# A change to a kernel

A Trainium2 kernel in raw Bass. Each change is traced through the code before it is run; then its result is given, and at the end why.

## The inputs

From the reference program:

~~~python
D_MODEL = 1024
BATCH = 1
SEQ = 512
DEPTH = 1
DA_HEADS = 8
DA_DH = 64
DA_QK = DA_HEADS * 2 * DA_DH
DA_V = DA_HEADS * 2 * DA_DH
DA_QBLOCK = 128
ROPE_THETA = 10000.0
GDN_HEADS = 8
GDN_DK = 128
GDN_DV = 128
GDN_QK = GDN_HEADS * GDN_DK
GDN_VW = GDN_HEADS * GDN_DV
GDN_CONV_DIM = 2 * GDN_QK + GDN_VW
CONV_K = 5
GDN_CHUNK = 64
N_EXPERTS = 16
EXPERT_FF = 2048
CAP_FACTOR = 2
NORM_EPS = 1e-6
IN_WIDTH = 2 * DA_QK + DA_V + GDN_CONV_DIM + GDN_VW + 4 * GDN_HEADS + 2 * D_MODEL
CHUNK = 64
Q_BLOCK = 128
A_HEADS = 4
A_HEAD_DIM = 128
A_WIDTH = A_HEADS * A_HEAD_DIM
A_KV_RANK = 128
IDX_HEADS = 8
IDX_DIM = 64
TOPK_MAX = 256
B_HEADS = 4
B_KEY_DIM = 128
B_VAL_DIM = 128
B_WIDTH = B_HEADS * B_VAL_DIM
B_FORGET = B_HEADS * B_KEY_DIM
D_MIX = A_WIDTH + B_WIDTH
REL_BUCKETS = 32
REL_MAX_DIST = 256
DEEPNORM_ALPHA = (2.0 * DEPTH) ** 0.25
DEEPNORM_BETA = (8.0 * DEPTH) ** -0.25
LN_EPS = 1e-5
RMS_EPS = 1e-6
D_IN_PROJ = int(sum(n for _, n in _SPLITS))
def setup_inputs(seed=0):
    out = dict(first_inputs(seed))
    for name, value in second_inputs(seed + 1).items():
        if name != "x":
            out[name + "_2"] = value
    return out
def setup_inputs(seed=0):
    import zlib
    import numpy as np
    out = dict(_drawn_inputs(seed))
    spreads = {}
    factors = {'gdn_norm_w': 5.323,
     'lambda_q1': 5.717,
     'lambda_k1': 8.0,
     'subln_w': 4.576,
     'norm2_w': 4.173,
     'norm_f_w': 2.734,
     'w_uk_2': 3.175,
     'kv_norm_g_2': 8.0,
     'rel_bias_2': 8.0,
     'lb_logits_2': 4.594,
     'hgrn_norm_g_2': 5.81,
     'ln_b_2': 2.87}
    for name, (base, spread) in spreads.items():
        noise = np.random.default_rng([zlib.crc32(name.encode()), seed]).standard_normal(out[name].shape)
        drawn = base * np.exp(spread * noise) if base else spread * noise
        out[name] = __import__('jax').numpy.asarray(drawn.astype(out[name].dtype))
    for name, factor in factors.items():
        out[name] = (out[name] * factor).astype(out[name].dtype)
    return out
~~~

## The kernel

This version passes the check below. Parts that the changes do not touch are left out, as marked.

~~~python
import math
from contextlib import ExitStack
import numpy as np
import concourse.bass as bass
from concourse import mybir
F32 = mybir.dt.float32
ALU = mybir.AluOpType
ACT = mybir.ActivationFunctionType
AX = mybir.AxisListType.X
P = 128
S = 512
NT = S // P
D = 1024
KD = D // P
HEADS = 8
# ... lines 16 to 20 left out
CAP = 2 * S // NE
# ... lines 22 to 25 left out
LEVELS = [1, 2, 4, 8, 16, 32, 64]
NL = len(LEVELS)
TOPK = 128
BIG = 3.0e38
# ... lines 30 to 37 stand in the diff
T_COS = T_ROT + P
T_SIN = T_COS + S
T_BUCKET = T_SIN + S
T_ALL = T_BUCKET + REL
def shape_table():
    i, j = np.arange(P)[:, None], np.arange(P)[None, :]
    t = np.zeros((P, T_ALL), np.float32)
    t[:, T_ID:T_ID + P] = i == j
    t[:, T_ONE:T_ONE + P] = 1.0
    t[:, T_LE:T_LE + P] = i <= j
# ... lines 48 to 55 stand in the diff
        for m in range(32):
            rot[b + m + 32, b + m] = -1.0
            rot[b + m, b + m + 32] = 1.0
    t[:, T_ROT:T_ROT + P] = rot
    inv = np.float32(10000.0) ** (-np.arange(0, 64, 2, dtype=np.float32) / np.float32(64))
    ang = np.arange(S, dtype=np.float32)[None, :] * inv[np.arange(P) % 32][:, None]
    t[:, T_COS:T_COS + S] = np.cos(ang)
    t[:, T_SIN:T_SIN + S] = np.sin(ang)
    rel = np.arange(REL) - 511
    n = np.abs(rel)
    nf = np.maximum(n, 1).astype(np.float32)
    large = 8 + (np.log(nf / np.float32(8)) / np.float32(math.log(256 / 8)) * np.float32(8)).astype(np.int32)
    bucket = np.where(rel > 0, 16, 0) + np.where(n < 8, n, np.minimum(large, 15))
# ... lines 69 to 83 left out
def build(nc, io):
    ctx = ExitStack()
    counts = {}
    with ctx:
# ... lines 88 to 100 left out
            cleared.extend(spent)
            spent.clear()
# ... lines 103 to 109 stand in the diff
        HT = sb("HT", KD * S)
        SL = [sb(f"SL{i}", SLAB) for i in range(4)]
        R12 = sb("R12", 2 * SLAB)
        R = [None, R12[:, 0:SLAB], R12[:, SLAB:2 * SLAB]] + [sb(f"R{i}", SLAB) for i in range(3, 7)]
        wab_ = sb("wab", KD * 32)
        small = sb("small", 1100)
        x3 = X[:, :].rearrange("p (t d) -> p t d", t=NT)
        hT = HT[:, :].rearrange("p (k s) -> p k s", k=KD)
        at = [0]
        def take(n):
            at[0] += n
            assert at[0] <= 1100
            return small[:, at[0] - n:at[0]]
# ... lines 123 to 129 left out
        gg = take(64)
        beta = take(64)
        eG = take(64)
        G = take(64)
        nbeG = take(64)
        decs = take(64)
        gl = take(64)
# ... lines 137 to 145 left out
        def A():
# ... lines 147 to 170 left out
        rows = R[6]
# ... lines 172 to 174 left out
        with nc.Block() as block:
            @block.sync
            def _(sp):
                for t in range(NT):
                    sp.dma_start(x3[:, t, :], io["x"][0, t * P:(t + 1) * P, :]).then_inc(tile_in[t], 16)
                sp.dma_start(tab[:, :], io["table"][:, 0:T_KEEP]).then_inc(tab_in, 16)
# ... lines 181 to 185 left out
            def _(act):
                a = A()
                conv_rows = io["conv_w"][0].rearrange("t (c p) -> (t c) p", p=P)
                act.dma_start(rows[0:120, 0:P], conv_rows).then_inc(rows_in, 16)
                at_row = 0
                for name, n in (("norm1_w", 8), ("norm2_w", 8), ("subln_w", 1), ("gdn_norm_w", 1),
# ... lines 192 to 194 left out
                    act.dma_start(rows[at_row:at_row + n, P:2 * P], src).then_inc(rows_in, 16)
                    at_row += n
                for i, name in enumerate(("lambda_q1", "lambda_k1", "lambda_q2", "lambda_k2")):
                    act.dma_start(lamrow[:, i, :], io[name].to_broadcast([P, 64])).then_inc(bc_in, 16)
                for i, name in enumerate(("a_log_fwd", "a_log_bwd", "dt_bias_fwd", "dt_bias_bwd")):
                    act.dma_start(al[:, 8 * i:8 * i + 8], io[name].to_broadcast([P, 8])).then_inc(bc_in, 16)
# ... lines 201 to 232 left out
            def _(pe):
# ... lines 234 to 236 left out
                pe.transpose(PS[7][:, 0:30], rows[0:30, P:2 * P], ident[0:30, 0:30]).then_inc(vec_t, 1)
# ... lines 238 to 488 left out
        gk = R[2][:, :].rearrange("p (h s) -> p h s", h=HEADS)
# ... lines 490 to 499 left out
        FAR = [u for u in SEQ if u >= NEAR]
        AT = {u: n for n, u in enumerate(FAR)}
# ... lines 502 to 508 left out
        with nc.Block() as block:
            @block.tensor
            def _(pe):
# ... lines 512 to 542 left out
                for p in range(NC3 + 2):
                    if 1 <= p <= NC3 and SEQ[p - 1] in NTH:
                        sums(SEQ[p - 1])
                    if p == 2:
# ... lines 547 to 550 left out
                        pe.matmul(PS[7][:, 0:64], ones, gg, start=True, stop=True).then_inc(pre["cum_done"], 1)
# ... lines 552 to 598 left out
            def _(dve):
                v = V()
                tt, stt = nc.vector.tensor_tensor, nc.vector.scalar_tensor_tensor
                def convolve(p):
                    u = SEQ[p]
                    x_ = raw_of(u)
                    if u in AT:
                        dve.wait_ge(p3_done, AT[u] + 1)
                    if p >= 3:
                        if SEQ[p - 3] in NTH:
                            dve.wait_ge(qk_norm, NTH[SEQ[p - 3]] + 1)
                        else:
                            dve.wait_ge(tr3, AT[SEQ[p - 3]] + 1)
# ... lines 612 to 622 left out
                for p in range(NC3 + 1):
# ... lines 624 to 631 left out
                    if p == 0:
                        for d in range(2):
                            v(nc.vector.tensor_scalar(cut[d], (tri_le, tri_ge)[d], BIG, -BIG, ALU.mult, ALU.add))
                        dve.wait_ge(pre["sp_ready"], 1)
                        v(stt(sa, sa, 0.0, sb_, ALU.max, ALU.add))
                        v(nc.vector.tensor_scalar(beta, beta, 1.0, None, ALU.add))
                        v(nc.vector.reciprocal(beta, beta))
                        v(stt(v16(gg), v16(sa), -1.0, al[:, 0:16].unsqueeze(1).to_broadcast([P, NT, 16]),
                              ALU.mult, ALU.mult), pre["g_ready"])
                    if p == 2:
                        dve.wait_ge(pre["cum_done"], 1)
                        v(nc.vector.tensor_copy(G, PS[6][:, 0:64]))
                        v(tt(decs, PS[7][:, 0:64], G, ALU.subtract), pre["G_ready"])
                    if p == 4:
                        dve.wait_ge(pre["sp_ready"], 2)
                        v(stt(nbeG, eG, -1.0, beta, ALU.mult, ALU.mult), pre["pre_ready"])
# ... lines 648 to 650 left out
        names = ("AT", "A", "X", "PM", "RR", "BV", "XT0", "XT1", "QK0", "QK1", "QD0", "QD1")
        bufs = [dict(zip(names, places[d * len(names):])) for d in range(2)]
# ... lines 653 to 659 stand in the diff
        E4 = {n: sem("d_" + n) for n in names}
# ... lines 661 to 666 stand in the diff
        def chunk(s, d):
            return s if d == 0 else NT - 1 - s
        def each(n):
            s, hg = PAIRS[n]
            for d in range(2):
                B = bufs[d]
                yield 2 * n + d, d, chunk(s, d), [hg * 4 + i for i in range(4)], B, {k: B[k + str(n % 2)] for k in ("XT", "QK", "QD")}
        def flat(ap):
            return ap.rearrange("p h n -> p (h n)")
        def bank(d, i):
            return PS[4 * d + i]
        def part(ps, i):
            return ps[:, i * P:(i + 1) * P]
        zs = R[5][:, :].rearrange("p (h s) -> p h s", h=HEADS)
        mT = R[6][:, :].rearrange("p (k s) -> p k s", k=KD)
        piece = [X[:, i * 1024:(i + 1) * 1024].rearrange("p (k n) -> p k n", k=KD) for i in range(2)]
# ... lines 683 to 686 left out
        piece_in = [sem(f"piece_in{i}") for i in range(2)]
        def extra(n, i):
# ... lines 689 to 695 stand in the diff
                for m, (kind, j) in enumerate(EXTRA):
                    if m >= 2:
# ... lines 698 to 704 left out
                sp.wait_ge(E4["BT_ready"], 2 * (NL - 2) * (len(PAIRS) - 1) + 2)
                load_slab(sp, 4, w_in[:, GATE_G:GATE_G + 512], 512)
# ... lines 707 to 724 stand in the diff
                    m = extra(n, i)
# ... lines 726 to 738 stand in the diff
                    m_.then_inc(E4["ex_done"], 1)
                def emptied(n, i):
                    m = extra(n, i)
                    if m is not None:
                        pe.wait_ge(E4["ex_out"], m + 1)
                        if EXTRA[m][0] != "attn":
                            pe.wait_ge(E4["ex_dve"], m + 1 - KD)
                def turn_A(n):
                    for q, d, c, heads, B, W in each(n):
                        pe.wait_ge(E4["A_ready"], q + 1)
                        for i in range(4):
# ... lines 750 to 794 stand in the diff
                def scan_v(n):
                    for q, d, c, heads, B, W in each(n):
                        pe.wait_ge(E4["rr_ready"], q + 1)
                        pe.wait_ge(E4["XL_ready"], q + 1)
                        for i in range(4):
                            m = pe.matmul(part(bank(d, 3), i), W["XT"][:, i, :], B["RR"][:, i, :], start=True, stop=True)
                        m.then_inc(E4["vn_done"], 1)
                def scan_o(n):
                    for q, d, c, heads, B, W in each(n):
                        pe.wait_ge(E4["vn_ready"], q + 1)
                        for i, h in enumerate(heads):
                            pe.matmul(part(bank(d, 3), i), B["RR"][:, i, :], W["QK"][:, i, :], start=True, stop=False)
                            m = pe.matmul(part(bank(d, 3), i), St[:, d * 8 + h, :], W["QD"][:, i, :], start=False, stop=True)
                        m.then_inc(E4["o_done"], 1)
                def scan_s(n):
                    for q, d, c, heads, B, W in each(n):
                        pe.wait_ge(E4["o_ready"], q + 1)
                        pe.wait_ge(E4["vs_ready"], q + 1)
# ... lines 813 to 822 stand in the diff
                    if inv:
                        turn_A(n)
                    if scan:
                        scan_v(n - 1)
                    more(n, 1)
# ... lines 828 to 839 stand in the diff
                nc.scalar.preload_act_table_set("exp_and_others")
                def copy_out(wait, n, dst, src, done):
                    act.wait_ge(wait, n)
                    a(nc.scalar.activation(flat(dst), src[:, :], ACT.Copy), done)
                def more(n, i):
                    m = extra(n, i)
                    if m is None:
                        return
                    kind, j = EXTRA[m]
                    act.wait_ge(E4["ex_done"], m + 1)
                    if kind == "attn":
                        a(nc.scalar.activation(mT[:, j, :], extra_bank(i)[:, :], ACT.Copy, scale=0.5), E4["ex_out"])
                    else:
                        if kind == "z":
                            act.wait_ge(E4["ex_dve"], j + 1)
# ... lines 855 to 878 stand in the diff
                    more(n, 1)
                    more(n, 2)
                    if n < len(PAIRS):
                        for l in range(1, NL):
                            evac_P(n, l)
            @block.gpsimd
# ... lines 885 to 907 stand in the diff
                    if n < len(PAIRS):
# ... lines 909 to 915 stand in the diff
                tt = nc.vector.tensor_tensor
                f4 = lambda ap: ap.rearrange("p (h n) -> p h n", h=4)
                def more(n, i):
                    m = extra(n, i)
                    if m is None or EXTRA[m][0] == "attn":
                        return
                    kind, j = EXTRA[m]
                    dve.wait_ge(E4["ex_out"], m + 1)
                    if kind == "gate":
# ... lines 925 to 980 stand in the diff
        spent.extend([proj_done, raw_ready, rot_done, rope_done, slab_used, va_evac, score_done, max_ready,
                      exp_done, pd_ready, pT_done, pT_ready, pv_done, oT_evac, rstd2, sq_ready, ss_done, norm_done,
# ... lines 983 to 1013 left out
        PER = 12
        DOWN = (0, 2, 1, 3)
# ... lines 1016 to 1021 left out
        def load2(eng, i):
            name, c0 = PROJ2[i]
            if name == "misc":
                dst = SL[i % 2][:, 0:KD * MISC].rearrange("p (k n) -> p k n", k=KD)
                for to, c, n in ((0, A_CKV, P), (P, A_IK, 64), (P + 64, A_IK, 64), (2 * P, A_IW, 8)):
                    eng.dma_start(dst[:, :, to:to + n], w2[:, c:c + n].rearrange("(k p) n -> p k n", p=P)).then_inc(slab_in[i % 2], 16)
# ... lines 1028 to 1032 left out
        def expert_slab(eng, r):
            x, part = r // PER, r % PER
            if part < 8:
                w, rows, f0 = (w_gate, w_up)[part // 4], 256, part % 4 * 256
            else:
                w, rows, f0 = w_down, 512, DOWN[part - 8] * 512
            src = w[x, f0:f0 + rows, :].rearrange("(p k) n -> p (k n)", p=P)
            eng.dma_start(RING[r % NR][:, :], src).then_inc(ring_in[r % NR], 16)
        with nc.Block() as block:
            @block.sync
            def _(sp):
# ... lines 1044 to 1049 left out
                for r in range(NE * PER):
                    if r == 0:
                        sp.wait_ge(p5, KD)
                    elif r == 2:
                        sp.wait_ge(p5, 2 * KD)
                        sp.dma_start(n2row, io["norm2_w"].to_broadcast([P, D])).then_inc(E6["n2"], 16)
# ... lines 1056 to 1067 left out
            def _(pe):
# ... lines 1069 to 1186 left out
                for q in range(NPAIR):
# ... lines 1188 to 1213 left out
                    for n in range(2 * NT):
# ... lines 1215 to 1217 left out
                        pe.matmul(OB[half][:, :], STc[:, t, :], YP[:, half * 512:(half + 1) * 512], start=True, stop=True)\
                          .then_inc(E7["o_done"], 1)
            @block.scalar
            def _(act):
# ... lines 1222 to 1249 left out
                def gathered(q, hf):
                    act.wait_ge(E7["xg"], 2 * q + hf + 1)
                    nc.scalar.activation(XC[q % 2][:, 4 * hf:4 * hf + 4, :], OB[hf][:, :].rearrange("p (k n) -> p k n", k=4),
                                         ACT.Copy).then_inc(E7["xc"], 1)
# ... lines 1254 to 1266 left out
            def _(dve):
# ... lines 1268 to 1312 left out
                for q in range(NPAIR):
                    for e in range(2):
# ... lines 1315 to 1322 left out
                        rows = slice(e * CAP, (e + 1) * CAP)
                        nc.vector.tensor_copy(YP[rows, 0:512], DB[0:CAP, :])
                        nc.vector.tensor_copy(YP[rows, 512:1024], DB[CAP:P, :]).then_inc(E7["y"], 1)
# ... lines 1326 to 1328 left out
                    for n in range(2 * NT):
                        t, half = n // 2, n % 2
                        xs = x3[:, t, half * 512:(half + 1) * 512]
                        dve.wait_ge(E7["o_done"], 8 * q + n + 1)
                        tt(xs, xs, OB[half][:, :], ALU.add).then_inc(E7["o_free"], 1)
        spent.extend([p5, gate5, merge5, m5, out5, *E4.values(), *E6.values(), *E7.values()])
        clear_spent()
# ... lines 1336 to 1342 stand in the diff
        with nc.Block() as block:
            @block.sync
            def _(sp):
                sp.dma_start(nfrow, io["norm_f_w"].unsqueeze(0).to_broadcast([P, D])).then_inc(E8["nf"], 16)
                sp.dma_start(kvrow, io["kv_norm_g_2"].to_broadcast([P, P])).then_inc(E8["misc"], 16)
                sp.dma_start(w_uk, io["w_uk_2"][0].rearrange("h d r -> d h r")).then_inc(E8["misc"], 16)
# ... lines 1349 to 1351 left out
            def _(act):
                a = A()
# ... lines 1354 to 1357 left out
                for k in range(KD):
                    act.wait_ge(E8["t_done"], k + 1)
                    a(nc.scalar.activation(hT[:, k, :], PS[k % 4][:, :], ACT.Copy), E8["t_evac"])
# ... lines 1361 to 1424 left out
        with nc.Block() as block:
# ... lines 1426 to 1446 left out
            def _(pool):
# ... lines 1448 to 1458 left out
                pool.wait_ge(E12["Q"], NL)
# ... lines 1460 to 1463 left out
            def _(pe):
# ... lines 1465 to 1499 left out
                def turn_keys():
                    pe.wait_ge(E12["kd"], 1)
                    pe.wait_ge(E12["sc"], S_AT[NL - 1] + 2)
# ... lines 1503 to 1508 left out
                def scan(c):
                    if c == 0:
                        pe.wait_ge(E12["te"], 4)
                        pe.wait_ge(E12["qe"], 1)
                        pe.wait_ge(E12["sc"], S_AT[NL] + 2)
# ... lines 1514 to 1540 left out
                def q_lat(h):
# ... lines 1542 to 1547 left out
                    pe.matmul(PS[5 - h % 2][:, :], w_uk[:, h, :], aqT[:, h, :], start=True, stop=True).then_inc(E9["ql"], 1)
# ... lines 1549 to 1590 left out
            def _(act):
# ... lines 1592 to 1602 left out
                for n, (i, name, j) in enumerate(UNITS):
# ... lines 1604 to 1644 left out
                    if n == LEVEL0 + NL:
                        act.wait_ge(E12["s"], S_AT[NL - 1] + 2)
                        a(cp(FB[0], bb, ACT.Exp), E12["e"])
                        a(cp(eL, c16(bb)[:, :, P - 1], ACT.Exp), E12["el"])
                        act.wait_ge(E12["diff"], NL + 1)
# ... lines 1650 to 1675 left out
            def _(dve):
# ... lines 1677 to 1702 left out
                def add(i):
# ... lines 1704 to 1737 left out
                def scan(c):
# ... lines 1739 to 1743 left out
                    for h in range(4):
                        ps = PS[4 + c % 2][:, h * P:(h + 1) * P]
                        sem_ = E12["S"] if h == 3 else None
                        if c == 0:
                            v(nc.vector.tensor_copy(Sb[:, h, :], ps), sem_)
                        else:
                            v(stt(Sb[:, h, :], Sb[:, h, :], eL[:, 4 * h + c:4 * h + c + 1], ps, ALU.mult, ALU.add), sem_)
# ... lines 1751 to 1889 left out
        E13 = {n: sem("l_" + n) for n in ("rows", "y", "x", "sum", "nm", "var", "out", "st")}
        with nc.Block() as block:
            @block.sync
            def _(sp):
                sp.dma_start(lgrow, io["ln_g_2"].to_broadcast([P, D])).then_inc(E13["rows"], 16)
                sp.dma_start(lbrow, io["ln_b_2"].to_broadcast([P, D])).then_inc(E13["rows"], 16)
# ... lines 1896 to 1920 left out
            def _(dve):
                v = V()
                dve.wait_ge(E13["rows"], 32)
# ... lines 1924 to 1952 left out
~~~

## The check

Each version is built for the chip and then run in the instruction-level simulator with its race detector on. The run must end, and the outputs must be finite and agree with the reference within bounds. A version can fail by a data race, a semaphore race, a deadlock, NaN or inf, wrong values, a read of memory that it has not written, or a refusal by the build. The simulator fills memory that was never written with NaN and refuses most reads of bytes that still belong to an earlier tile.

## Change 1, to the kernel above

~~~diff
--- before.py
+++ after.py
@@ -30,8 +30,8 @@
 STRUCK = 3.2e38
 ALPHA = 2.0 ** 0.25
 REL = 640
-T_ID, T_ONE, T_LE, T_GE, T_LOW = 0, 128, 256, 384, 512
-T_UP = T_LOW + NL * P
+T_ID, T_ONE, T_LE, T_GE, T_PACK = 0, 128, 256, 384, 512
+T_UP = T_PACK + 13 * 64
 T_IOTA = T_UP + NL * P
 T_KEEP = T_IOTA + CAP
 T_ROT = T_KEEP
@@ -48,8 +48,11 @@
     t[:, T_GE:T_GE + P] = i >= j
     for n, s in enumerate(LEVELS):
         low = (i // (2 * s) == j // (2 * s)) & (i % (2 * s) >= s) & (j % (2 * s) < s)
-        t[:, T_LOW + n * P:T_LOW + (n + 1) * P] = low
         t[:, T_UP + n * P:T_UP + (n + 1) * P] = low.T
+        if s < 64:
+            for h, m in enumerate((low, low.T)):
+                t[:, T_PACK + (6 * h + n) * 64:T_PACK + (6 * h + n + 1) * 64] = np.tile(m[0:64, 0:64], (2, 1))
+    t[:, T_PACK + 768:T_PACK + 832] = np.tile(np.eye(64), (2, 1))
     t[:, T_IOTA:T_IOTA + CAP] = np.arange(1, CAP + 1)
     rot = np.zeros((P, P), np.float32)
     for b in (0, 64):
@@ -103,7 +106,8 @@
         tab = sb("tab", T_KEEP)
         ident, ones = tab[:, T_ID:T_ID + P], tab[:, T_ONE:T_ONE + P]
         tri_le, tri_ge = tab[:, T_LE:T_LE + P], tab[:, T_GE:T_GE + P]
-        low = [tab[:, T_LOW + n * P:T_LOW + (n + 1) * P] for n in range(NL)]
+        low64, up64 = ([tab[:, T_PACK + (6 * h + n) * 64:T_PACK + (6 * h + n + 1) * 64] for n in range(NL - 1)] for h in range(2))
+        ident64 = tab[:, T_PACK + 768:T_PACK + 832]
         up = [tab[:, T_UP + n * P:T_UP + (n + 1) * P] for n in range(NL)]
         iota = tab[:, T_IOTA:T_IOTA + CAP]
         X = sb("X", NT * D)
@@ -653,7 +657,7 @@
         St = X[:, 2048:4096].rearrange("p (a d) -> p a d", a=2 * HEADS)
         OG = SL[3][:, :]
         ogT = OG.rearrange("p (h s) -> p h s", h=HEADS)
-        names = ("st_zero", "gram_done", "diff_ready", "dec_ready",
+        names = ("st_zero", "gram_done", "row_done", "row_read", "diff_ready", "ae_ready", "qe_ready", "dec_ready",
                  "decm_ready", "A_ready", "at_done", "AT_ready", "X_ready", "T_done", "XT_ready", "XL_ready", "BT_ready", "P_done", "P_ready",
                  "XX_done", "ks_done", "bv_ready", "rr_ready", "vn_done", "vn_ready", "vs_ready", "o_done", "s_done",
                  "o_ready", "S_ready", "sq4", "ss4", "rstd4", "og_ready", "ex_done", "ex_out", "ex_dve")
@@ -661,6 +665,10 @@
         PAIRS = [(s, hg) for s in range(NT) for hg in range(2)]
         def all4(ap):
             return ap.unsqueeze(1).to_broadcast([P, 4, P])
+        def four(ap):
+            return ap.unsqueeze(1).to_broadcast([P, 4, 64])
+        def packed(ap, at=0):
+            return flat(ap)[:, at:at + 256].rearrange("p (h n) -> p h n", h=4)
         def cols4(ap, c, d, hg):
             n = c * 16 + d * 8 + hg * 4
             return bc(ap[:, n:n + 4], P)
@@ -689,7 +697,10 @@
             m = EX0[n] + i
             return m if m < EX0[n + 1] else None
         def extra_bank(i):
-            return (bank(0, 0), bank(1, 0), bank(0, 2))[i]
+            return (bank(0, 0), bank(0, 1), bank(1, 1))[i]
+        BLK = (slice(0, 64), slice(64, 128))
+        def goes_on(n):
+            return PAIRS[n][0] < NT - 1
         with nc.Block() as block:
             @block.sync
             def _(sp):
@@ -707,18 +718,28 @@
             @block.tensor
             def _(pe):
                 pe.wait_ge(E4["st_zero"], 1)
-                def gram(n):
+                def rows(n):
                     for q, d, c, heads, B, W in each(n):
-                        cs = slice(c * P, (c + 1) * P)
-                        for i, h in enumerate(heads):
-                            col = c * 16 + d * 8 + h
-                            pe.matmul(part(bank(d, 0), i), gg[:, col:col + 1].to_broadcast([P, P]),
-                                      (tri_le, tri_ge)[d], start=True, stop=True)
                         if n:
                             pe.wait_ge(E4["XL_ready"], q - 1)
                         for i, h in enumerate(heads):
-                            pe.matmul(part(bank(d, 1), i), gk[:, h, cs], gk[:, h, cs], start=True, stop=True)
+                            col = c * 16 + d * 8 + h
+                            m = pe.transpose(part(bank(d, 0), i), G[:, col:col + 1].to_broadcast([P, P]), ident)
+                        m.then_inc(E4["row_done"], 1)
+                def gram_k(n, d_):
+                    for q, d, c, heads, B, W in each(n):
+                        if d == d_:
+                            if n:
+                                emptied(n - 1, 1 + d)
+                            for i, h in enumerate(heads):
+                                kc = gk[:, h, c * P:(c + 1) * P]
+                                pe.matmul(part(bank(d, 1), i), kc, kc, start=True, stop=True)
+                def gram_q(n):
+                    for q, d, c, heads, B, W in each(n):
+                        if n:
+                            pe.wait_ge(E4["XT_ready"], (n * (NL - 1) - 1) * 2 + d + 1)
                         for i, h in enumerate(heads):
+                            cs = slice(c * P, (c + 1) * P)
                             m = pe.matmul(part(bank(d, 2), i), gk[:, h, cs], gq[:, h, cs], start=True, stop=True)
                         m.then_inc(E4["gram_done"], 1)
                 def more(n, i):
@@ -726,13 +747,16 @@
                     if m is None:
                         return
                     pe.wait_ge(piece_in[m % 2], 16 * (m // 2 + 1))
-                    if n < len(PAIRS):
-                        if i < 2:
-                            pe.wait_ge(E4["dec_ready"], 2 * n + i + 1)
+                    if n == len(PAIRS):
+                        if i == 0:
+                            pe.wait_ge(E4["XL_ready"], 2 * n - 1)
                         else:
-                            pe.wait_ge(E4["X_ready"], n * 2 * (NL - 1) + 1)
-                    elif i == 2:
-                        pe.wait_ge(E4["XT_ready"], 2 * (NL - 1) * n - 1)
+                            emptied(n - 1, i)
+                    elif i == 0:
+                        pe.wait_ge(E4["dec_ready"], 2 * n + 1)
+                        pe.wait_ge(E4["row_read"], 2 * n + 1)
+                    else:
+                        pe.wait_ge(E4["AT_ready"], 2 * n + i)
                     src = oaT if EXTRA[m][0] == "attn" else hT
                     for k in range(KD):
                         m_ = pe.matmul(extra_bank(i)[:, :], piece[m % 2][:, k, :], src[:, k, :], start=(k == 0), stop=(k == KD - 1))
@@ -750,45 +774,63 @@
                             m = pe.transpose(part(bank(d, 1), i), B["A"][:, i, :], ident)
                         m.then_inc(E4["at_done"], 1)
                 def side(d, outer):
-                    return slice(64, 128) if (d == 0) == outer else slice(0, 64)
-                def turn_X(n, l, q, d, B):
-                    pe.wait_ge(E4["X_ready"], (n * (NL - 1) + l) * 2 + d + 1)
-                    if l == 0 and d == 0:
-                        emptied(n, 2)
-                    for i in range(4):
-                        m = pe.transpose(part(bank(d, 2), i), B["X"][:, i, :], ident)
-                    m.then_inc(E4["T_done"], 1)
-                def level_P(n, l):
+                    return BLK[(d == 0) == outer]
+                def level_P(n, l, d_):
                     for q, d, c, heads, B, W in each(n):
-                        turn_X(n, l - 1, q, d, B)
-                        if l == 1:
-                            emptied(n, d)
-                        if l < NL - 1:
+                        if d == d_:
+                            pe.wait_ge(E4["X_ready"], (n * (NL - 1) + l - 1) * 2 + d + 1)
+                            if l == 1 and d == 0:
+                                emptied(n, 0)
                             pe.wait_ge(E4["BT_ready"], (n * (NL - 2) + l - 1) * 2 + d + 1)
                             for i in range(4):
-                                m = pe.matmul(part(bank(d, 0), i), B["A"][:, i, :], B["X"][:, i, :], start=True, stop=True)
-                        else:
+                                for r in BLK:
+                                    m = pe.matmul(bank(d, 0)[r, 64 * i:64 * i + 64], packed(B["A"])[r, i, :], packed(B["X"])[r, i, :],
+                                                  start=True, stop=True)
+                            m.then_inc(E4["P_done"], 1)
+                def level_X(n, l, d_):
+                    for q, d, c, heads, B, W in each(n):
+                        if d == d_:
+                            pe.wait_ge(E4["P_ready"], (n * (NL - 1) + l - 1) * 2 + d + 1)
+                            pe.wait_ge(E4["XT_ready"], (n * (NL - 1) + l - 1) * 2 + d + 1)
+                            for i in range(4):
+                                for r in BLK:
+                                    m = pe.matmul(bank(d, 0)[r, 256 + 64 * i:256 + 64 * i + 64], packed(B["X"], 256)[r, i, :],
+                                                  packed(B["PM"])[r, i, :], start=True, stop=True)
+                            m.then_inc(E4["XX_done"], 1)
+                def level_XT(n, l, d_):
+                    for q, d, c, heads, B, W in each(n):
+                        if d == d_:
+                            for i in range(4):
+                                for r in BLK:
+                                    m = pe.matmul(bank(d, 2)[r, 64 * i:64 * i + 64], packed(B["PM"])[r, i, :], packed(B["X"], 256)[r, i, :],
+                                                  start=True, stop=True)
+                            m.then_inc(E4["T_done"], 1)
+                def widest_P(n):
+                    pe.wait_ge(E4["X_ready"], (n + 1) * (NL - 1) * 2)
+                    for i in range(4):
+                        for q, d, c, heads, B, W in each(n):
                             r, w = side(d, False), side(d, True)
-                            for i in range(4):
-                                m = pe.matmul(bank(d, 0)[w, 64 * i:64 * i + 64], B["AT"][r, i, w], B["X"][r, i, r], start=True, stop=True)
-                        m.then_inc(E4["P_done"], 1)
-                def level_X(n, l):
-                    for q, d, c, heads, B, W in each(n):
-                        pe.wait_ge(E4["P_ready"], (n * (NL - 1) + l - 1) * 2 + d + 1)
-                        pe.wait_ge(E4["XT_ready"], (n * (NL - 1) + l - 1) * 2 + d + 1)
-                        if l < NL - 1:
-                            for i in range(4):
-                                m = pe.matmul(part(bank(d, 1), i), W["XT"][:, i, :], B["PM"][:, i, :], start=True, stop=True)
-                        else:
+                            m = pe.matmul(bank(d, 0)[w, 64 * i:64 * i + 64], packed(B["AT"], 256)[r, i, :], packed(B["X"])[r, i, :],
+                                          start=True, stop=True)
+                            if i == 3:
+                                m.then_inc(E4["P_done"], 1)
+                def widest_X(n):
+                    pe.wait_ge(E4["P_ready"], (n + 1) * (NL - 1) * 2)
+                    pe.wait_ge(E4["XT_ready"], (n + 1) * (NL - 1) * 2)
+                    for i in range(4):
+                        for q, d, c, heads, B, W in each(n):
                             r, w = side(d, False), side(d, True)
-                            for i in range(4):
-                                m = pe.matmul(bank(d, 1)[r, 64 * i:64 * i + 64], flat(B["PM"])[w, 64 * i:64 * i + 64], W["XT"][w, i, w],
-                                              start=True, stop=True)
-                        m.then_inc(E4["XX_done"], 1)
+                            m = pe.matmul(bank(d, 0)[r, 256 + 64 * i:256 + 64 * i + 64], packed(B["PM"])[w, i, :], W["XT"][w, i, w],
+                                          start=True, stop=True)
+                            if i == 3:
+                                m.then_inc(E4["XX_done"], 1)
                 def scan_ks(n):
                     for q, d, c, heads, B, W in each(n):
                         if n >= 1:
-                            pe.wait_ge(E4["S_ready"], q - 1)
+                            if goes_on(n - 1):
+                                pe.wait_ge(E4["S_ready"], q - 1)
+                            else:
+                                pe.wait_ge(E4["o_ready"], q - 1)
                         for i, h in enumerate(heads):
                             m = pe.matmul(part(bank(d, 3), i), gk[:, h, c * P:(c + 1) * P], St[:, d * 8 + h, :], start=True, stop=True)
                         m.then_inc(E4["ks_done"], 1)
@@ -813,10 +855,13 @@
                         for i, h in enumerate(heads):
                             m = pe.matmul(part(bank(d, 3), i), gkt[:, c, h, :], B["BV"][:, i, :], start=True, stop=True)
                         m.then_inc(E4["s_done"], 1)
+                for d in range(2):
+                    gram_k(0, d)
+                gram_q(0)
                 for n in range(len(PAIRS) + 1):
                     inv, scan = n < len(PAIRS), n >= 1
                     if inv:
-                        gram(n)
+                        rows(n)
                     if scan:
                         scan_ks(n - 1)
                     more(n, 0)
@@ -828,12 +873,25 @@
                     if scan:
                         scan_o(n - 1)
                     more(n, 2)
-                    if scan:
+                    if scan and goes_on(n - 1):
                         scan_s(n - 1)
                     if inv:
-                        for l in range(1, NL):
-                            level_P(n, l)
-                            level_X(n, l)
+                        for l in range(1, NL - 1):
+                            level_P(n, l, 0)
+                            if l > 1:
+                                level_XT(n, l - 1, 1)
+                            level_P(n, l, 1)
+                            level_X(n, l, 0)
+                            level_XT(n, l, 0)
+                            level_X(n, l, 1)
+                        level_XT(n, NL - 2, 1)
+                        if n + 1 < len(PAIRS):
+                            gram_k(n + 1, 0)
+                        widest_P(n)
+                        if n + 1 < len(PAIRS):
+                            gram_k(n + 1, 1)
+                            gram_q(n + 1)
+                        widest_X(n)
             @block.scalar
             def _(act):
                 a = A()
@@ -855,24 +913,25 @@
                         a(nc.scalar.activation(zs[:, j, :], extra_bank(i)[:, :], ACT.Tanh, scale=0.5), E4["ex_out"])
                 def evac_P(n, l):
                     for q, d, c, heads, B, W in each(n):
-                        copy_out(E4["T_done"], (n * (NL - 1) + l - 1) * 2 + d + 1, W["XT"], bank(d, 2), E4["XT_ready"])
-                        if l < NL - 1:
-                            copy_out(E4["P_done"], (n * (NL - 1) + l - 1) * 2 + d + 1, B["PM"], bank(d, 0), E4["P_ready"])
-                        else:
-                            w = slice(64, 128) if d == 0 else slice(0, 64)
-                            act.wait_ge(E4["P_done"], (n * (NL - 1) + l - 1) * 2 + d + 1)
-                            a(nc.scalar.activation(flat(B["PM"])[w, 0:256], bank(d, 0)[w, 0:256], ACT.Copy), E4["P_ready"])
+                        act.wait_ge(E4["P_done"], (n * (NL - 1) + l - 1) * 2 + d + 1)
+                        w = slice(0, P) if l < NL - 1 else BLK[1 - d]
+                        a(nc.scalar.activation(flat(B["PM"])[w, 0:256], bank(d, 0)[w, 0:256], ACT.Copy), E4["P_ready"])
                 for n in range(len(PAIRS) + 1):
                     if n < len(PAIRS):
                         for q, d, c, heads, B, W in each(n):
+                            act.wait_ge(E4["row_done"], q + 1)
+                            a(nc.scalar.activation(flat(W["QD"]), bank(d, 0)[:, :], ACT.Exp), E4["dec_ready"])
+                        for q, d, c, heads, B, W in each(n):
                             act.wait_ge(E4["diff_ready"], q + 1)
-                            a(nc.scalar.activation(B["A"], B["A"], ACT.Exp))
-                            a(nc.scalar.activation(W["QK"], W["QK"], ACT.Exp))
-                            a(nc.scalar.activation(flat(W["QD"]), bank(d, 0)[:, :], ACT.Exp), E4["dec_ready"])
+                            a(nc.scalar.activation(B["A"], B["A"], ACT.Exp), E4["ae_ready"])
+                            a(nc.scalar.activation(W["QK"], W["QK"], ACT.Exp), E4["qe_ready"])
                     more(n, 0)
                     if n < len(PAIRS):
                         for q, d, c, heads, B, W in each(n):
-                            copy_out(E4["at_done"], q + 1, B["AT"], bank(d, 1), E4["AT_ready"])
+                            act.wait_ge(E4["at_done"], q + 1)
+                            for to, r, w in ((0, BLK[0], BLK[0]), (0, BLK[1], BLK[1]), (256, BLK[d], BLK[1 - d])):
+                                a(nc.scalar.activation(packed(B["AT"], to)[r], bank(d, 1)[r, :].rearrange("p (h n) -> p h n", h=4)[:, :, w], ACT.Copy),
+                                  E4["AT_ready"] if to else None)
                     if n:
                         for q, d, c, heads, B, W in each(n - 1):
                             copy_out(E4["vn_done"], q + 1, B["RR"], bank(d, 3), E4["vn_ready"])
@@ -885,23 +944,28 @@
             def _(pool):
                 g = G_()
                 tt = nc.gpsimd.tensor_tensor
-                g(nc.gpsimd.memset(St, 0.0), E4["st_zero"])
+                g(nc.gpsimd.memset(St, 0.0))
+                for d in range(2):
+                    for b in range(2):
+                        g(nc.gpsimd.memset(bufs[d]["XT" + str(b)][BLK[1 - d], :, BLK[d]], 0.0), E4["st_zero"] if d and b else None)
                 for n in range(len(PAIRS) + 1):
                     if n:
                         for q, d, c, heads, B, W in each(n - 1):
                             if n >= 2:
-                                pool.wait_ge(E4["s_done"], q - 1)
+                                pool.wait_ge(E4["s_done" if goes_on(n - 2) else "rr_ready"], q - 1)
                             g(tt(B["BV"], gv[:, c, heads[0]:heads[0] + 4, :], cols4(beta, c, d, heads[0] // 4), ALU.mult), E4["bv_ready"])
                     if n < len(PAIRS):
                         for q, d, c, heads, B, W in each(n):
+                            pool.wait_ge(E4["ae_ready"], q + 1)
+                            g(tt(B["A"], B["A"], cols4(beta, c, d, heads[0] // 4), ALU.mult), E4["decm_ready"])
+                        for q, d, c, heads, B, W in each(n):
                             pool.wait_ge(E4["dec_ready"], q + 1)
-                            g(tt(B["A"], B["A"], cols4(beta, c, d, heads[0] // 4), ALU.mult), E4["decm_ready"])
                             g(tt(W["QD"], W["QD"], gq[:, heads[0]:heads[0] + 4, c * P:(c + 1) * P], ALU.mult))
                         for q, d, c, heads, B, W in each(n):
                             pool.wait_ge(E4["AT_ready"], q + 1)
                             pool.wait_ge(E4["X_ready"], n * 2 * (NL - 1) + d + 1)
-                            g(tt(B["A"], B["AT"], all4((up, low)[d][1]), ALU.mult), E4["BT_ready"])
-                    if n:
+                            g(tt(packed(B["A"]), packed(B["AT"]), four((up64, low64)[d][1]), ALU.mult), E4["BT_ready"])
+                    if n and goes_on(n - 1):
                         for q, d, c, heads, B, W in each(n - 1):
                             pool.wait_ge(E4["vn_ready"], q + 1)
                             g(tt(B["BV"], B["RR"], cols4(decs, c, d, heads[0] // 4), ALU.mult), E4["vs_ready"])
@@ -909,7 +973,7 @@
                         for l in range(2, NL - 1):
                             for q, d, c, heads, B, W in each(n):
                                 pool.wait_ge(E4["P_done"], (n * (NL - 1) + l - 2) * 2 + d + 1)
-                                g(tt(B["A"], B["AT"], all4((up, low)[d][l]), ALU.mult), E4["BT_ready"])
+                                g(tt(packed(B["A"]), packed(B["AT"]), four((up64, low64)[d][l]), ALU.mult), E4["BT_ready"])
             @block.vector
             def _(dve):
                 v = V()
@@ -925,56 +989,80 @@
                         v(nc.vector.scalar_tensor_tensor(mT[:, j, :], zs[:, j, :], 1.0, mT[:, j, :], ALU.add, ALU.mult), E4["ex_dve"])
                     else:
                         v(nc.vector.scalar_tensor_tensor(zs[:, j, :], zs[:, j, :], 1.0, extra_bank(i)[:, :], ALU.add, ALU.mult), E4["ex_dve"])
+                def outputs(n):
+                    for q, d, c, heads, B, W in each(n):
+                        o = ogT[:, heads[0]:heads[0] + 4, c * P:(c + 1) * P]
+                        dve.wait_ge(E4["o_done"], q + 1)
+                        if PAIRS[n][0] < NT // 2:
+                            v(nc.vector.tensor_copy(o, f4(bank(d, 3)[:, :])), E4["o_ready"])
+                        else:
+                            v(tt(o, o, f4(bank(d, 3)[:, :]), ALU.add), E4["o_ready"])
+                def states(n):
+                    for q, d, c, heads, B, W in each(n):
+                        dve.wait_ge(E4["s_done"], q + 1)
+                        for i, h in enumerate(heads):
+                            col = c * 16 + d * 8 + h
+                            v(nc.vector.scalar_tensor_tensor(St[:, d * 8 + h, :], St[:, d * 8 + h, :], gl[:, col:col + 1],
+                                                             part(bank(d, 3), i), ALU.mult, ALU.add),
+                              E4["S_ready"] if i == 3 else None)
                 def level(n, l):
                     for q, d, c, heads, B, W in each(n):
                         dve.wait_ge(E4["XX_done"], (n * (NL - 1) + l - 1) * 2 + d + 1)
                         if l < NL - 1:
-                            v(tt(B["X"], B["X"], f4(bank(d, 1)[:, :]), ALU.subtract), E4["X_ready"])
+                            v(tt(packed(B["X"]), packed(B["X"]), f4(bank(d, 0)[:, 256:512]), ALU.subtract), E4["X_ready"])
+                            dve.wait_ge(E4["T_done"], (n * (NL - 2) + l - 1) * 2 + d + 1)
+                            xt, dt = packed(B["X"], 256), f4(bank(d, 2)[:, 0:256])
+                            if l < NL - 2:
+                                v(tt(xt, xt, dt, ALU.subtract), E4["XT_ready"])
+                            else:
+                                for b, r in enumerate(BLK):
+                                    v(tt(W["XT"][r, :, r], xt[r], dt[r], ALU.subtract), E4["XT_ready"] if b else None)
                         else:
-                            r, w = (slice(0, 64), slice(64, 128)) if d == 0 else (slice(64, 128), slice(0, 64))
-                            dve.wait_ge(E4["XT_ready"], (n * (NL - 1) + l - 1) * 2 + d + 1)
-                            v(nc.vector.tensor_scalar(W["XT"][r, :, w], bank(d, 1)[r, 0:256].rearrange("p (h n) -> p h n", h=4), -1.0, None,
-                                                      ALU.mult), E4["XL_ready"])
+                            r, w = BLK[d], BLK[1 - d]
+                            v(nc.vector.tensor_scalar(W["XT"][r, :, w], f4(bank(d, 0)[r, 256:512]), -1.0, None, ALU.mult), E4["XL_ready"])
+                def right(n, d_):
+                    for q, d, c, heads, B, W in each(n):
+                        if d == d_:
+                            dve.wait_ge(E4["ks_done"], q + 1)
+                            v(tt(B["RR"], f4(bank(d, 3)[:, :]), cols4(nbeG, c, d, heads[0] // 4), ALU.mult))
+                            dve.wait_ge(E4["bv_ready"], q + 1)
+                            v(tt(B["RR"], B["RR"], B["BV"], ALU.add), E4["rr_ready"])
                 for n in range(len(PAIRS) + 1):
                     inv, scan = n < len(PAIRS), n >= 1
                     if inv:
                         for q, d, c, heads, B, W in each(n):
-                            dve.wait_ge(E4["gram_done"], q + 1)
-                            v(tt(B["A"], f4(bank(d, 0)[:, :]), cols4(G, c, d, heads[0] // 4), ALU.subtract))
+                            dve.wait_ge(E4["row_done"], q + 1)
+                            v(tt(B["A"], f4(bank(d, 0)[:, :]), cols4(G, c, d, heads[0] // 4), ALU.subtract), E4["row_read"])
                             v(tt(W["QK"], B["A"], all4(cut[d]), ALU.min))
                             v(nc.vector.scalar_tensor_tensor(B["A"], B["A"], -1.0, all4(cut[1 - d]), ALU.mult, ALU.min), E4["diff_ready"])
                     if scan:
-                        for q, d, c, heads, B, W in each(n - 1):
-                            dve.wait_ge(E4["ks_done"], q + 1)
-                            v(tt(B["RR"], f4(bank(d, 3)[:, :]), cols4(nbeG, c, d, heads[0] // 4), ALU.mult))
-                            dve.wait_ge(E4["bv_ready"], q + 1)
-                            v(tt(B["RR"], B["RR"], B["BV"], ALU.add), E4["rr_ready"])
+                        right(n - 1, 0)
                     if inv:
                         for q, d, c, heads, B, W in each(n):
                             dve.wait_ge(E4["decm_ready"], q + 1)
+                            dve.wait_ge(E4["gram_done"], q + 1)
                             v(tt(B["A"], f4(bank(d, 1)[:, :]), B["A"], ALU.mult), E4["A_ready"])
+                    if scan:
+                        right(n - 1, 1)
+                    if inv:
+                        for q, d, c, heads, B, W in each(n):
+                            for r in BLK:
+                                v(tt(packed(B["X"])[r], B["A"][r, :, r], four((low64, up64)[d][0])[r], ALU.mult))
+                            v(tt(packed(B["X"]), four(ident64), packed(B["X"]), ALU.subtract), E4["X_ready"])
+                        for q, d, c, heads, B, W in each(n):
+                            dve.wait_ge(E4["qe_ready"], q + 1)
                             v(tt(W["QK"], f4(bank(d, 2)[:, :]), W["QK"], ALU.mult))
-                            v(tt(B["X"], B["A"], all4((low, up)[d][0]), ALU.mult))
-                            v(tt(B["X"], all4(ident), B["X"], ALU.subtract), E4["X_ready"])
+                        for q, d, c, heads, B, W in each(n):
+                            dve.wait_ge(E4["AT_ready"], q + 1)
+                            v(tt(packed(B["X"], 256), packed(B["AT"]), four((up64, low64)[d][0]), ALU.mult))
+                            v(tt(packed(B["X"], 256), four(ident64), packed(B["X"], 256), ALU.subtract), E4["XT_ready"])
                     more(n, 0)
+                    more(n, 1)
                     if scan:
-                        for q, d, c, heads, B, W in each(n - 1):
-                            o = ogT[:, heads[0]:heads[0] + 4, c * P:(c + 1) * P]
-                            dve.wait_ge(E4["o_done"], q + 1)
-                            if PAIRS[n - 1][0] < NT // 2:
-                                v(nc.vector.tensor_copy(o, f4(bank(d, 3)[:, :])), E4["o_ready"])
-                            else:
-                                v(tt(o, o, f4(bank(d, 3)[:, :]), ALU.add), E4["o_ready"])
-                    more(n, 1)
+                        outputs(n - 1)
                     more(n, 2)
-                    if scan:
-                        for q, d, c, heads, B, W in each(n - 1):
-                            dve.wait_ge(E4["s_done"], q + 1)
-                            for i, h in enumerate(heads):
-                                col = c * 16 + d * 8 + h
-                                v(nc.vector.scalar_tensor_tensor(St[:, d * 8 + h, :], St[:, d * 8 + h, :], gl[:, col:col + 1],
-                                                                 part(bank(d, 3), i), ALU.mult, ALU.add),
-                                  E4["S_ready"] if i == 3 else None)
+                    if scan and goes_on(n - 1):
+                        states(n - 1)
                     if inv:
                         for l in range(1, NL):
                             level(n, l)
@@ -1336,7 +1424,7 @@
         nfrow = R[1][:, 0:D]
         junk = R[5][:, :].rearrange("p (t d) -> p t d", t=NT)
         E8 = {n: sem("f_" + n) for n in ("nf", "rstd", "x", "t_done", "t_evac", "misc")}
-        w_uk = tab[:, T_LOW:T_LOW + 512].rearrange("p (h r) -> p h r", h=4)
+        w_uk = tab[:, T_PACK:T_PACK + 512].rearrange("p (h r) -> p h r", h=4)
         onehot = R[1][0:32, 2560:2560 + REL]
         rb = R[1][0:32, 3200:3204]
         kvrow = stat128
~~~

### Trace

1. The hunks, in order.
- Table constants and `shape_table`: seven `low` masks become 13 packed 64-column masks; `T_UP` moves from 1408 to 1344.
- `tab` views: `low64`, `up64`, `ident64` replace `low`.
- Semaphores: adds `row_done`, `row_read`, `ae_ready`, `qe_ready`; helpers `four`, `packed`.
- `extra_bank` becomes (0,0), (0,1), (1,1); adds `BLK`, `goes_on`.
- PE: `gram` splits into `rows`, `gram_k`, `gram_q`; `more` gets new waits; levels work on packed 64-blocks and compute X transposed; `scan_s` is skipped for the last chunk.
- ACT: exps split; AT packed; XT copies dropped.
- Pool: XT corner memsets; waits changed.
- DVE: order changed, packed updates.
- `w_uk` moves to `T_PACK`.

2. Table. Masks fill `(6*h+n)*64` for h 0..1, n 0..5, so 0..767, and the identity 768..831; 512+832=1344 equals `T_UP`. The table shrinks by 64 columns. `w_uk` takes 512..1023, loaded in a later block, when the packed masks have no printed reader. No overlap.

3. `rows`. `pe.transpose(part(bank(d, 0), i), G[:, col:col+1].to_broadcast([P, P]), ident)` gives out[i,j]=G[j], the same row the old matmul of `gg` with the triangle gave. G comes from the earlier block. For n=1, d=0, q=2 the wait is `XL_ready` >= 1, the DVE read of bank (0,0) from n=0. The ACT read of that bank's first half closed at `P_ready`, awaited by `widest_X`. The write is ordered.

4. Who reads bank(d,0) after `row_done`? ACT: `act.wait_ge(E4["row_done"], q + 1)` then Exp into QD. DVE: the same wait, then the subtract with `row_read`. Nothing orders ACT's read against DVE's; formerly ACT waited for `diff_ready`. No bytes are written by either, so it is no read/write hazard. The Trainium skill's PSUM page does say that a ScalarE read and a VectorE read of one bank and quadrant collide on the chip. Whether the simulator's detector counts two reads is not printed. The suspicion stays open. The next writer of bank (0,0), `more(n, 0)`, waits for both `dec_ready` and `row_read` at 2n+1, so both are covered against PE.

5. A and QK. DVE writes A, `diff_ready`; ACT exps, `ae_ready`; Pool multiplies, `decm_ready`; DVE multiplies by bank(d,1) after `gram_done`, `A_ready`; PE transposes. Each hop has its own semaphore. QK goes through `qe_ready`. QD: ACT then Pool through `dec_ready`; `scan_o` follows a `BT_ready` wait, which Pool posts after the QD multiply. Rewriting the QD slot at n+2 follows `row_done`, behind `scan_o(n)` on PE, whose matmuls complete in order by the TensorE page.

6. Counts, with NL-1=6. X_ready per n: 2 initial + 5 levels*2 = 12. XT_ready: 2 + 10 = 12. P_done and XX_done: 10 + 2 widest = 12. T_done: 10 = 2*(NL-2). BT_ready: 2 + 4*2 = 10. `gram_q(n+1)` waits for 12(n+1)-1+d: the last XT_ready for that d, after DVE's last read of bank(d,2). All match.

7. Level order, first trip: P(1,0), P(1,1), X(1,0), XT(1,0), X(1,1), then P(2,0), XT(1,1), P(2,1). T_done runs (1,0), (1,1), (2,0), as DVE expects. Can DVE stall before (1,1)? P(2,0) needs X_ready of (1,0), posted before DVE waits on T_done(1,1), and BT for l=2, which needs only P_done of l=1. XT(1,1) then issues. P(2,1) needs X_ready(1,1), which follows XX_done(1,1), already issued. No cycle. The last level: XT(5,1) issues before `widest_P`, so XT_ready reaches 12(n+1).

8. Bank(d,0) in levels: P writes columns 0..255, ACT reads; X waits `P_ready` before writing 256..511; DVE reads; the next P waits X_ready. PE and readers alternate. PM is rewritten only after P_done of the next level, behind XT(l,d) on PE. In `level_P`, `level_X` and `level_XT`, row tiles 0 and 64 write one bank, but into partitions 0..63 and 64..127. The PSUM page measured its TensorE collision within one quadrant, and these differ.

9. Algebra. P is (BT).T X = A_l X; X update uses X.T as stationary, giving X A_l X; XT is PM.T X.T, its transpose. For d=0 widest, r=BLK[0], w=BLK[1]; AT at 256 holds partitions BLK[0], columns BLK[1], giving A[w,r]X_r; `widest_X` gives the transposed corner at rows r, columns w, negated. For d=1 the halves swap consistently in `BLK[d]`. XT's opposite corner, `[BLK[1-d], :, BLK[d]]`, is zeroed for both buffers before `st_zero`, and its diagonal blocks are written at l=5. All parts that `scan_v` reads are written.

10. Extras. Bank (0,1) for i=1 waits AT_ready 2n+1, bank (1,1) for i=2 waits 2n+2. `gram_k(n+1, d)` waits `emptied(n, 1+d)`, which matches those banks. At n=8, i=0 waits XL_ready 15, the d=0 corner of n=7; i=1,2 wait for the n=7 extras. With no extra there, AT_ready was implied by BT_ready. Ordered.

11. Skipped states. `goes_on` is true for n=0..5, false for 6, 7. `scan_ks(6)` waits S_ready 11, 12, the final 12. `scan_ks(7)` waits o_ready 13, 14, covering bank(d,3); its states came from n=5. Pool BV for pair 7 waits rr_ready 13, 14, DVE's last use of BV. `vs_ready` and `s_done` stop at 12 and no printed wait asks more. No hang.

12. New DVE order: `right(n-1,0)` needs ks_done, which PE issues before `more(n,0)` and `turn_A`; `right(n-1,1)` comes before X. `scan_v` needs both and precedes `more(n,1)`. `outputs` follow `more(n,1)`, whose ex_out does not need that trip's `scan_o`. ACT's AT copies precede its vn copies, as turn_A precedes scan_v. No cycle. The sync wait on BT_ready 72 keeps its meaning.

13. Forecast: nothing printed gives a wrong value, stale read or hang. The riskiest new access is the unordered pair of PSUM reads of bank(d,0) in step 4; no line orders them, but both only read, and the following writer of bank (0,0) waits on `dec_ready` and `row_read`. A pass is the likelier result; a bank-conflict report on those reads is the main alternative.

Verdict before the run: it passes the check (chance of passing: 68 in 100).

### Result

The version failed with a data race.

~~~text
PsumBankConflict: PSUM bank conflict (core 0): Activation READ(PS0) and the earlier DVE READ(PS0) both use PSUM bank 0, partitions 0-31, and nothing orders them: the earlier instruction is DVE instruction #448 and engine Activation is only synchronized with DVE instructions through #447.
Prior Instruction I-7840 : DVE TensorTensor wait:S[d_row_done]>=1 out=[dt.float32@SL0_set+512:[[4096, 128], [1, 512]]] in=[dt.float32@PS0_set:[[512, 128], [1, 512]], dt.float32@small_set+410:[[1100, 128], [1, 4], [0, 128]]] op=AluOpType.subtract  update:S[d_row_read]++1
Current Instruction I-6736 : ACT Activation wait:S[d_row_done]>=1 out=[dt.float32@SL1_set+1024:[[4096, 128], [1, 512]]] in=[dt.float32@PS0_set:[[512, 128], [1, 512]], 0, 1, 0] func=ActivationFunctionType.Exp  update:S[d_dec_ready]++1
~~~

## Trying a fix

Step 4 found it. Activation's Exp, I-6736, and DVE's subtract, I-7840, instruction #448, both read PS0 after `d_row_done` >= 1; Activation is synchronized only through DVE #447. The Exp must follow `row_read`, which that subtract already posts; this loop line cures both directions.

~~~diff
--- before.py
+++ after.py
@@ -920,5 +920,5 @@
                     if n < len(PAIRS):
                         for q, d, c, heads, B, W in each(n):
-                            act.wait_ge(E4["row_done"], q + 1)
+                            act.wait_ge(E4["row_read"], q + 1)
                             a(nc.scalar.activation(flat(W["QD"]), bank(d, 0)[:, :], ACT.Exp), E4["dec_ready"])
                         for q, d, c, heads, B, W in each(n):
~~~

The subtract posts `row_read` once per q after its own wait on `row_done`, so q + 1 orders the Exp after both the transposes and the DVE read. DVE reaches that subtract without needing ACT's work of the same trip, so no cycle arises. The other shared banks alternate through semaphores. The remaining risk is a fault later in the packed levels that the early stop hid. Chance of passing: 80 in 100.

The patched version passed the check.

The run confirms that ordering Exp behind `row_read` cures the reported conflict and uncovers no further fault in this check; the patched version was not run on a chip. What is given up is the overlap of that Exp with the same direction's subtract and, for d=1, also with DVE's min and `scalar_tensor_tensor` for d=0, which come before that subtract; the earlier Exp and the split semaphores stay. PE's own `row_read` wait is now implied by `dec_ready`. Leaving ACT on `row_done` and making DVE wait for `dec_ready` before the subtract would also order the pair; that was not run.

## Why change 1 failed

The deciding rule is that of the Trainium skill's PSUM page: ScalarE and VectorE may not access one bank and quadrant at the same time, reads included. Before the change, ACT waited for `diff_ready`, which DVE posts after its subtract, ahead of all three Exps.

That page measured such a pair of reads as `PSUM_COLLISION` with status 1004, and says colliding readers mostly get wrong data. A chip is therefore exposed whenever the reads overlap.

The trace in hindsight. Step 4 reached the exact pair but did not call it a fault. That no bytes are written rules out only a data hazard, and the step left open whether the detector counts two reads, although the rule it cited and the removed wait on `diff_ready` already made the pair a fault.

Step 13 discounted it with "both only read" and leaned on the later PE writer's waits. Those order PE after the reads, but not the reads against each other. The patched version keeps both waits and adds the missing order between the readers.

The semaphore totals in steps 6 and 11 hold when recounted.

To carry over. When a change moves one engine's PSUM access to an earlier semaphore, check that it is still ordered against every access by another engine to that bank and quadrant, reads included. A later writer that waits for both readers does not order them against each other.
